# Attention softmax: negative scale folded into the query gain, minimum in place of maximum, prompt probability transposes all evacuated on the scalar engine

A Trainium2 kernel in raw Bass, reviewed for correctness before it was run.

## The reference

~~~python
import jax, jax.numpy as jnp
from jax import lax
import numpy as np
D_MODEL = 1024
BATCH = 1
SEQ = 512
DEPTH = 2
DEC_BATCH = 1
DEC_SEQ = 64
PAST_LEN = 1024
CHUNK = 64
Q_BLOCK = 128
N_HEADS = 8
QK_NOPE = 64
QK_ROPE = 32
QK_HEAD = QK_NOPE + QK_ROPE
V_HEAD = 64
Q_LORA = 256
KV_LORA = 128
ROPE_THETA = 10000.0
ATTN_WIDTH = N_HEADS * V_HEAD
GMLP_GROUPS = 8
GMLP_GROUP_DIM = 64
GMLP_WIDTH = GMLP_GROUPS * GMLP_GROUP_DIM
GMLP_CHUNK = 128
MIX_WIDTH = ATTN_WIDTH + GMLP_WIDTH
IN_COLS = Q_LORA + KV_LORA + QK_ROPE + 2 * GMLP_WIDTH
SPLITS = (Q_LORA, Q_LORA + KV_LORA, Q_LORA + KV_LORA + QK_ROPE,
          Q_LORA + KV_LORA + QK_ROPE + GMLP_WIDTH)
D_FF = ((-(-8 * D_MODEL // 3) + 255) // 256) * 256
EPS = 1e-6
NEG_INF = -1e30
kernel_name = 'hybrid_mla_gmlp_stream_step'
def rms_norm(x, g):
    xf = x.astype(jnp.float32)
    y = xf * lax.rsqrt(jnp.mean(jnp.square(xf), axis=-1, keepdims=True) + EPS)
    return (y * g.astype(jnp.float32)).astype(x.dtype)
def layer_norm(x, g, b):
    xf = x.astype(jnp.float32)
    mu = jnp.mean(xf, axis=-1, keepdims=True)
    xc = xf - mu
    y = xc * lax.rsqrt(jnp.mean(jnp.square(xc), axis=-1, keepdims=True) + EPS)
    return (y * g.astype(jnp.float32) + b.astype(jnp.float32)).astype(x.dtype)
def rope_angles(pos):
    half = QK_ROPE // 2
    inv = ROPE_THETA ** (-jnp.arange(half, dtype=jnp.float32) / half)
    ang = pos.astype(jnp.float32)[:, None] * inv[None, :]
    return jnp.cos(ang), jnp.sin(ang)
def apply_rope(x, cos, sin):
    half = QK_ROPE // 2
    xf = x.astype(jnp.float32)
    x1, x2 = xf[..., :half], xf[..., half:]
    return jnp.concatenate([x1 * cos - x2 * sin, x1 * sin + x2 * cos], axis=-1).astype(x.dtype)
def attend_block(qb, qpos_b, k, v, kpos):
    s = jnp.einsum('bqhe,bkhe->bhqk', qb, k, preferred_element_type=jnp.float32) * (QK_HEAD ** -0.5)
    vis = (kpos[None, :] // CHUNK) <= (qpos_b[:, None] // CHUNK)
    s = jnp.where(vis[None, None], s, NEG_INF)
    p = jax.nn.softmax(s, axis=-1)
    return jnp.einsum('bhqk,bkhd->bqhd', p.astype(v.dtype), v)
def block_causal_attention(q, k, v, qpos, kpos):
    B, S, H, E = q.shape
    if S <= Q_BLOCK:
        return attend_block(q, qpos, k, v, kpos)
    nb = S // Q_BLOCK
    qb = q.reshape(B, nb, Q_BLOCK, H, E).transpose(1, 0, 2, 3, 4)
    ob = lax.map(lambda a: attend_block(a[0], a[1], k, v, kpos), (qb, qpos.reshape(nb, Q_BLOCK)))
    return ob.transpose(1, 0, 2, 3, 4).reshape(B, S, H, V_HEAD)
def spatial_gating(u, v, ln_g, ln_b, w_s, b_s):
    B, S, _ = u.shape
    L = min(S, GMLP_CHUNK)
    nc = S // L
    ug = jax.nn.gelu(u).reshape(B, S, GMLP_GROUPS, GMLP_GROUP_DIM)
    vn = layer_norm(jax.nn.gelu(v).reshape(B, S, GMLP_GROUPS, GMLP_GROUP_DIM), ln_g, ln_b)
    idx = jnp.arange(L)
    causal = (idx[:, None] // CHUNK) >= (idx[None, :] // CHUNK)
    ws = jnp.where(causal[None], w_s[:, :L, :L], 0.0)
    mixed = jnp.einsum('gij,bcjgd->bcigd', ws, vn.reshape(B, nc, L, GMLP_GROUPS, GMLP_GROUP_DIM))
    mixed = mixed + b_s[:, :L].T[None, None, :, :, None]
    out = ug * mixed.reshape(B, S, GMLP_GROUPS, GMLP_GROUP_DIM)
    return out, vn.reshape(B, S, GMLP_WIDTH)
def hybrid_layer(x, pos, ckv_past, kr_past, p):
    B, S, _ = x.shape
    h = rms_norm(x, p['g_mix'])
    z = h @ p['w_in']
    q_lat, c_kv, k_r, u, v = jnp.split(z, SPLITS, axis=-1)
    cos, sin = rope_angles(pos)
    q = (rms_norm(q_lat, p['g_q_lora']) @ p['w_q_up']).reshape(B, S, N_HEADS, QK_HEAD)
    q_nope = rms_norm(q[..., :QK_NOPE], p['g_qn'])
    q_rope = apply_rope(rms_norm(q[..., QK_NOPE:], p['g_qr']), cos[:, None, :], sin[:, None, :])
    q = jnp.concatenate([q_nope, q_rope], axis=-1)
    c_kv = rms_norm(c_kv, p['g_kv_lora'])
    k_r = apply_rope(rms_norm(k_r, p['g_kr']), cos, sin)
    if ckv_past is None:
        ckv_all, kr_all, kpos = c_kv, k_r, pos
    else:
        ckv_all = jnp.concatenate([ckv_past, c_kv], axis=1)
        kr_all = jnp.concatenate([kr_past, k_r], axis=1)
        kpos = jnp.arange(ckv_all.shape[1])
    T = ckv_all.shape[1]
    kv = (ckv_all @ p['w_kv_up']).reshape(B, T, N_HEADS, QK_NOPE + V_HEAD)
    k_nope = rms_norm(kv[..., :QK_NOPE], p['g_kn'])
    v_att = kv[..., QK_NOPE:]
    k = jnp.concatenate([k_nope, jnp.broadcast_to(kr_all[:, :, None, :], (B, T, N_HEADS, QK_ROPE))], axis=-1)
    o_att = block_causal_attention(q, k, v_att, pos, kpos)
    o_gm, v_rows = spatial_gating(u, v, p['gm_ln_g'], p['gm_ln_b'], p['gm_w_s'], p['gm_b_s'])
    merged = jnp.concatenate([rms_norm(o_att, p['g_out_att']).reshape(B, S, ATTN_WIDTH),
                              rms_norm(o_gm, p['g_out_gm']).reshape(B, S, GMLP_WIDTH)], axis=-1)
    x = x + merged @ p['w_o']
    h2 = rms_norm(x, p['g_ffn'])
    x = x + (jax.nn.silu(h2 @ p['w_gate']) * (h2 @ p['w_up'])) @ p['w_down']
    return x, c_kv, k_r, v_rows
def setup_inputs(seed: int = 0) -> dict:
    key = jax.random.key(seed)
    ks = jax.random.split(key, 26)
    def nrm(k, shape, scale):
        return scale * jax.random.normal(k, shape, jnp.float32)
    def gain(k, shape):
        return 1.0 + 0.02 * jax.random.normal(k, shape, jnp.float32)
    return {
        'x_prompt': nrm(ks[0], (BATCH, SEQ, D_MODEL), 1.0),
        'x_sample': nrm(ks[1], (DEC_BATCH, DEC_SEQ, D_MODEL), 1.0),
        'cache_ckv': nrm(ks[2], (DEPTH, DEC_BATCH, PAST_LEN, KV_LORA), 1.0),
        'cache_krope': nrm(ks[3], (DEPTH, DEC_BATCH, PAST_LEN, QK_ROPE), 1.0),
        'g_mix': gain(ks[4], (DEPTH, D_MODEL)),
        'w_in': nrm(ks[5], (DEPTH, D_MODEL, IN_COLS), D_MODEL ** -0.5),
        'g_q_lora': gain(ks[6], (DEPTH, Q_LORA)),
        'w_q_up': nrm(ks[7], (DEPTH, Q_LORA, N_HEADS * QK_HEAD), Q_LORA ** -0.5),
        'g_qn': gain(ks[8], (DEPTH, QK_NOPE)),
        'g_qr': gain(ks[9], (DEPTH, QK_ROPE)),
        'g_kv_lora': gain(ks[10], (DEPTH, KV_LORA)),
        'g_kr': gain(ks[11], (DEPTH, QK_ROPE)),
        'w_kv_up': nrm(ks[12], (DEPTH, KV_LORA, N_HEADS * (QK_NOPE + V_HEAD)), KV_LORA ** -0.5),
        'g_kn': gain(ks[13], (DEPTH, QK_NOPE)),
        'gm_ln_g': gain(ks[14], (DEPTH, GMLP_GROUPS, GMLP_GROUP_DIM)),
        'gm_ln_b': nrm(ks[15], (DEPTH, GMLP_GROUPS, GMLP_GROUP_DIM), 0.02),
        'gm_w_s': nrm(ks[16], (DEPTH, GMLP_GROUPS, GMLP_CHUNK, GMLP_CHUNK), GMLP_CHUNK ** -0.5),
        'gm_b_s': 1.0 + nrm(ks[17], (DEPTH, GMLP_GROUPS, GMLP_CHUNK), 0.1),
        'g_out_att': gain(ks[18], (DEPTH, N_HEADS, V_HEAD)),
        'g_out_gm': gain(ks[19], (DEPTH, GMLP_GROUPS, GMLP_GROUP_DIM)),
        'w_o': nrm(ks[20], (DEPTH, MIX_WIDTH, D_MODEL), MIX_WIDTH ** -0.5),
        'g_ffn': gain(ks[21], (DEPTH, D_MODEL)),
        'w_gate': nrm(ks[22], (DEPTH, D_MODEL, D_FF), D_MODEL ** -0.5),
        'w_up': nrm(ks[23], (DEPTH, D_MODEL, D_FF), D_MODEL ** -0.5),
        'w_down': nrm(ks[24], (DEPTH, D_FF, D_MODEL), D_FF ** -0.5),
    }
def reference(x_prompt, x_sample, cache_ckv, cache_krope, g_mix, w_in, g_q_lora, w_q_up,
              g_qn, g_qr, g_kv_lora, g_kr, w_kv_up, g_kn, gm_ln_g, gm_ln_b, gm_w_s, gm_b_s,
              g_out_att, g_out_gm, w_o, g_ffn, w_gate, w_up, w_down):
    past = cache_ckv.shape[2]
    pos_p = jnp.arange(x_prompt.shape[1])
    pos_s = past + jnp.arange(x_sample.shape[1])
    yp, ys = x_prompt, x_sample
    ckv_p, kr_p, ckv_s, kr_s, gv_s = [], [], [], [], []
    for l in range(DEPTH):
        p = {'g_mix': g_mix[l], 'w_in': w_in[l], 'g_q_lora': g_q_lora[l], 'w_q_up': w_q_up[l],
             'g_qn': g_qn[l], 'g_qr': g_qr[l], 'g_kv_lora': g_kv_lora[l], 'g_kr': g_kr[l],
             'w_kv_up': w_kv_up[l], 'g_kn': g_kn[l], 'gm_ln_g': gm_ln_g[l], 'gm_ln_b': gm_ln_b[l],
             'gm_w_s': gm_w_s[l], 'gm_b_s': gm_b_s[l], 'g_out_att': g_out_att[l],
             'g_out_gm': g_out_gm[l], 'w_o': w_o[l], 'g_ffn': g_ffn[l], 'w_gate': w_gate[l],
             'w_up': w_up[l], 'w_down': w_down[l]}
        yp, c, r, _ = hybrid_layer(yp, pos_p, None, None, p)
        ckv_p.append(c)
        kr_p.append(r)
        ys, c, r, gv = hybrid_layer(ys, pos_s, cache_ckv[l], cache_krope[l], p)
        ckv_s.append(c)
        kr_s.append(r)
        gv_s.append(gv)
    return (yp, ys, jnp.stack(ckv_p), jnp.stack(kr_p), jnp.stack(ckv_s), jnp.stack(kr_s), jnp.stack(gv_s))
_drawn_inputs = setup_inputs
def setup_inputs(seed=0):
    import zlib
    import numpy as np
    out = dict(_drawn_inputs(seed))
    spreads = {}
    factors = {'g_q_lora': 3.794,
     'g_qn': 3.848,
     'g_qr': 8.0,
     'g_kr': 2.697,
     'g_kn': 4.231,
     'gm_ln_g': 2.796,
     'gm_ln_b': 2.779,
     'g_out_att': 3.657,
     'g_out_gm': 3.891,
     'g_ffn': 3.585}
    for name, (base, spread) in spreads.items():
        noise = np.random.default_rng([zlib.crc32(name.encode()), seed]).standard_normal(out[name].shape)
        drawn = base * np.exp(spread * noise) if base else spread * noise
        out[name] = __import__('jax').numpy.asarray(drawn.astype(out[name].dtype))
    for name, factor in factors.items():
        out[name] = (out[name] * factor).astype(out[name].dtype)
    return out
~~~

## The kernel before

This version passed the check below.

Parts that the change does not touch are left out, as marked.

~~~python
from contextlib import ExitStack
import numpy as np
import concourse.bass as bass
from concourse import mybir
D_MODEL, SEQ, DEC, DEPTH, PAST = 1024, 512, 64, 2, 1024
HEADS, NOPE, ROPE, VDIM = 8, 64, 32, 64
QK = NOPE + ROPE
Q_LORA, KV_LORA = 256, 128
GROUPS, GDIM = 8, 64
WIDTH = GROUPS * GDIM
D_FF = 2816
CHUNK = 64
EPS = 1e-6
SCALE = float(QK) ** -0.5
NEG_INF = -1e30
THETA = 10000.0
P = 128
TOK = SEQ + DEC
HALF = TOK // 2
KT = D_MODEL // P
TILE_AT = [0, 128, 256, 384, TOK - P]
NT = len(TILE_AT)
PT_ = SEQ // P
CACHE_TILES = PAST // P
S_KEYS = PAST + DEC
ALL_KEYS = S_KEYS + SEQ
KV_KR = KV_LORA + ROPE
BLOCK = 2048
COLS = BLOCK // KT
FPAIRS = D_FF // COLS
BODIES = (FPAIRS - 1) // 2
# ... lines 32 to 34 left out
ALU = mybir.AluOpType
ACT = mybir.ActivationFunctionType
AX = mybir.AxisListType
G_MIX, G_FFN, G_QL, G_BS, G_OUT = 0, 16, 32, 36, 52
G_QN, G_KN = 68, 70
G_BS_S = 72
G_ROWS = 88
# ... lines 42 to 44 left out
class Ring:
    def __init__(self):
        self.units, self.values, self.done = [], {}, 0
    def before(self):
        return self.units[-8].freed if len(self.units) >= 8 else None
    def add(self, sem, with_last=False):
        if not with_last:
# ... lines 52 to 56 left out
    def skip(self):
        self.units.append(Unit(len(self.units), self.done, None, self.before()))
    def repeat(self, first, times):
        body = self.units[first:]
        size = len(body)
        sem = body[0].freed[0]
        assert size % 8 == 0 and all(u.freed[0] == sem for u in body)
        per = len({u.freed[1] for u in body})
        for t in range(1, times):
# ... lines 66 to 75 left out
class Slots:
    def __init__(self):
        self.raw, self.n_split, self.last = [], 0, {}
    def load(self, split=True):
        self.raw.append(self.n_split if split else None)
        self.n_split += split
        return len(self.raw) - 1
# ... lines 83 to 96 left out
S_TILES, P_TILES = prep_tiles()
PREPS = len(S_TILES) + len(P_TILES)
SPREADS = CACHE_TILES + PT_
S_SPANS = [(0, 512), (512, 512), (1024, 64)]
S_TRANS = [(0, 4), (4, 4), (8, 1)]
HEAD_PAIRS = HEADS // 2
P_STEPS = [(i, h, n) for i, n in ((0, 4), (1, 2), (2, 1), (3, 1)) for h in range(0, HEADS, n)]
STEPS = HEAD_PAIRS + len(P_STEPS)
O_PARTS = [(PT_ * WIDTH, HEAD_PAIRS)] + [(i * WIDTH, HEADS) for i in range(PT_)]
SQUARED = {"o0": 1, "g0": 2, "g1": 3, "g2": 4, "o1": 5, "g3": 7, "o2": 9, "g4": 10, "o3": 17}
ASKED = {"o0": 3, "g0": 4, "g1": 5, "g2": 7, "o1": 8, "g3": 9, "o2": 11, "g4": 12, "o3": 19}
APPLIED = {"o0": 6, "o1": 11, "o2": 14, "o3": 21}
assert list(SQUARED) == list(ASKED)
W_O_HIGH = (12, 14)
MERGED = [KT, 4, 5, 6, 7, 0, 1, 2, 3]
SMALL, EARLY_GAINS, LATE_GAINS = 8, 3, 8
ROOTS = (["r1", "kv", "q", "ln"] + [f"b{n}" for n in range(PREPS)]
# ... lines 114 to 116 left out
def build_plan():
# ... lines 118 to 122 left out
    for l in range(DEPTH):
        L = {}
# ... lines 125 to 138 left out
        spreads = SPREADS * l
        def prep(out, todo, steps):
            nonlocal spreads
            for n in steps:
                if n < len(todo):
                    what, tile = todo[n]
                    spreads += what == "k" and tile != CACHE_TILES
                    out.append({"what": what, "tile": tile, "seq": len(L["preps"]), "spreads": spreads,
                                "up": (ring.add("qz_out" if what == "q" else "k_out"),
# ... lines 148 to 157 left out
        L["mix"] = [ring.add("mix_out") for _ in range(5)]
        L["s_steps"] = steps = [{} for _ in range(HEAD_PAIRS)]
        for n in range(HEAD_PAIRS + 2):
            if n >= HEAD_PAIRS:
                prep(L["p_preps"], P_TILES, [n - HEAD_PAIRS])
            if n < HEAD_PAIRS:
                steps[n]["s"] = [ring.add("s_exp") for _ in S_SPANS]
            if 1 <= n <= HEAD_PAIRS:
                steps[n - 1]["t"] = [ring.add("pt_dve"), ring.add("pt_act"), ring.add("pt_dve")]
            if n >= 2:
                steps[n - 2]["o"] = ring.add("o_out")
        prep(L["p_preps"], P_TILES, range(2, len(P_TILES) + 2))
        slots.used(L["wq"], L["p_preps"][-3]["up"][1])
        slots.used(L["wkv"], L["p_preps"][-1]["up"][1])
        L["p_steps"] = steps = [{} for _ in P_STEPS]
        for n in range(len(P_STEPS) + 3):
            if n < len(P_STEPS):
                steps[n]["s"] = ring.add("s_exp")
            if 2 <= n < len(P_STEPS) + 2:
                steps[n - 2]["t"] = ring.add("pt_act" if n % 2 == 0 else "pt_dve")
            if n >= 3:
                steps[n - 3]["o"] = ring.add("o_out")
        L["mt"] = {k: ring.add("merged_out") for k in MERGED}
        L["w_o"] = [slots.load() for _ in range(4)]
        if len(ring.units) % 2:
            ring.skip()
        L["wo"] = [[ring.add("wo_added", with_last=h > 0) for h in range(2)] for _ in range(KT)]
        for j, n in enumerate(L["w_o"]):
            slots.used(n, L["wo"][2 * j + 1][1])
        def pair_units(n, between=lambda: None):
            out = []
            for f in range(2):
                out.append([ring.add("ffn_out", with_last=h > 0) for h in range(2)])
                if f == 0:
                    between()
# ... lines 193 to 219 left out
def trunk(nc, a, out):
    ring, slots, gains_units, xt_units, plan, y_units = build_plan()
    sems = ExitStack()
    with sems:
        place_at = {}
        def place(name, shape, dtype, at):
            size = 4 * int(np.prod(shape[1:]))
            place_at[name] = (at, at + size)
            assert at % 32 == 0 and at + size <= nc.sbuf_top, (name, at, size)
            return nc.alloc_sbuf_tensor_at(name, shape, dtype, offset=at)
        at = -(-nc.sbuf_base // 32) * 32
# ... lines 231 to 336 left out
        ps = sems.enter_context(nc.psum_tensor("ps", [P, 8, 512], F32))
        S = {}
        def sem(name):
            S[name] = sems.enter_context(nc.semaphore(name))
# ... lines 341 to 387 left out
        def _(sp):
# ... lines 389 to 418 left out
            for l, L in enumerate(plan):
# ... lines 420 to 433 left out
                for n, src in zip(L["ffn_in"], (gate_src, up_src)):
                    load(n, by_k(n, COLS), src[0])
                if l + 1 < DEPTH:
                    small(l + 1)
                n0 = L["body_slots"][0]
# ... lines 439 to 454 left out
            sp.wait_ge(y_stored, 16 * NT)
            sp.wait_ge(rows_stored, 16 * 4 * DEPTH)
            sp.wait_ge(v_stored, 16 * DEPTH)
        @block.gpsimd
        def _(pool):
            chain = [0]
            def link(ins):
                chain[0] += 1
                ins.then_inc(pool_chain, 1)
# ... lines 464 to 475 left out
                    n = m * KT + k + 1
                    pool.wait_ge(squared, n)
                    if k:
                        pool.wait_ge(summed, n - 1)
                        ins = pool.tensor_tensor(sumsq[:, :], sumsq[:, :], gate[:, k % 2, :], ALU.add)
                    else:
                        ins = pool.tensor_copy(sumsq[:, :], gate[:, 0, :])
                    ins.then_inc(summed, 1)
            pool.memset(g_in[:, :], 0.0).then_inc(g_zeroed, 1)
            link(pool.memset(ident[:, :], 0.0))
            pool.affine_select(out=ident[:, :], in_=ident[:, :], compare_op=ALU.not_equal, fill=1.0, base=0,
                               pattern=[[-1, P]], channel_multiplier=1).then_inc(ident_ready, 1)
            pool.memset(ones[:, :], 1.0)
            pool.memset(ms[:, :], 1.0)
            pool.memset(mhalf[:, :], -0.5)
            pool.memset(gq[:, :], 1.0).then_inc(const_ready, 1)
            pool.wait_ge(const_ready, 1)
            for l, L in enumerate(plan):
                w_low(L["w_in"][0])
                sum_squares(2 * l, range(KT))
                w_low(L["w_in"][1], KT * KV_KR)
                root(l, "r1", NT)
                w_low(L["w_in"][2])
                root(l, "kv", 2 * NT)
                pool.wait_ge(ckv_normed, l + 1)
                if l == 0:
                    pool.wait_ge(trig_loaded, 16 * NT)
                h = ROPE // 2
                x1, x2 = kvz[:, :, KV_LORA:KV_LORA + h], kvz[:, :, KV_LORA + h:KV_KR]
                c, s = trig[:, :, 0:h], trig[:, :, h:ROPE]
                t1, t2 = kvsq[:, :, 0:h], kvsq[:, :, h:2 * h]
                link(pool.tensor_tensor(t1, x1, c, ALU.mult))
                link(pool.tensor_tensor(t2, x2, s, ALU.mult))
                link(pool.tensor_tensor(kr_n[:, :, 0:h], t1, t2, ALU.subtract))
                link(pool.tensor_tensor(t1, x1, s, ALU.mult))
                link(pool.tensor_tensor(t2, x2, c, ALU.mult))
                pool.tensor_tensor(kr_n[:, :, h:ROPE], t1, t2, ALU.add).then_inc(kr_turned, 1)
                w_low(L["w_in"][3])
# ... lines 514 to 518 left out
                def prep(t):
# ... lines 520 to 524 left out
                    if tile != CACHE_TILES:
                        if seq >= 4:
                            filled(pool, L["preps"][seq - 4]["turn"][1])
                        src = cache_kr[:, tile, :] if tile < CACHE_TILES else kr_n[:, tile - CACHE_TILES - 1, :]
                        pool.tensor_copy(tm[:, seq % 4, :, NOPE:QK],
                                         src.unsqueeze(1).to_broadcast([P, HEADS, ROPE])).then_inc(kr_spread, 1)
                    root(l, f"b{seq}", HEADS, nope.start)
# ... lines 532 to 578 left out
        def _(act):
# ... lines 580 to 607 left out
            def high_part(k, gcol):
                act.activation(hs_hi[:, k, :], xT[:, k, :], ACT.Copy, scale=gT[:, gcol + k:gcol + k + 1]
                               ).then_inc(hs_hi_done, 1)
            def square(m, k):
# ... lines 612 to 614 left out
            for l, L in enumerate(plan):
# ... lines 616 to 627 left out
                def prep_first(t):
# ... lines 629 to 635 left out
                    if t["what"] == "q":
# ... lines 637 to 640 left out
                        for e, u in enumerate(t["up"]):
                            filled(act, u)
                            src = bank(u, cols=4 * QK).rearrange("p (h c) -> p h c", c=QK)
                            act.activation(sq[:, seq % 2, 4 * e:4 * e + 4, :], src, ACT.Square,
                                           scale=r_q[:, tile:tile + 1])
                            act.activation(tm[:, seq % 4, 4 * e:4 * e + 4, :], src, ACT.Copy,
                                           scale=r_q[:, tile:tile + 1]).then_inc(S["qz_out"], 1)
                        return
                    uk, uv = t["up"]
                    rows = slice(0, key_tile(tile)[1])
                    src = bank(uk, rows).rearrange("p (h c) -> p h c", c=NOPE)
                    filled(act, uk)
                    act.activation(sq[rows, seq % 2, :, 0:NOPE], src, ACT.Square)
                    act.activation(tm[rows, seq % 4, :, 0:NOPE], src, ACT.Copy).then_inc(S["k_out"], 1)
                    filled(act, uv)
                    dst = v_s[rows, tile, :] if tile <= CACHE_TILES else v_p[:, tile - CACHE_TILES - 1, :]
                    act.activation(dst, bank(uv, rows), ACT.Copy).then_inc(S["v_out"], 1)
                def prep_turned(t):
                    tile, u = t["tile"], t["turn"][1]
                    filled(act, u)
                    src = ps[0:QK, u.bank, :].rearrange("p (h c) -> p h c", h=4)
                    if t["what"] == "q":
                        act.wait_ge(gq_ready, 2)
                        scale = gq[0:QK, l:l + 1]
                        if tile == PT_:
                            dst, src = qT_s[:, 4:8, :], src[:, :, DEC:P]
                        else:
                            dst = qT_p[:, 4:8, tile * P:(tile + 1) * P]
                    else:
                        scale = 1.0
                        c, w = key_tile(tile)
                        src = src[:, :, 0:w]
                        dst = kT_s[:, 4:8, c:c + w] if tile <= CACHE_TILES else kT_p[:, 4:8, c - S_KEYS:c - S_KEYS + w]
                    act.activation(dst, src, ACT.Copy, scale=scale).then_inc(S["qkt_act"], 1)
                def preps_run(todo, steps):
                    for n in steps:
                        if n < len(todo):
                            prep_first(todo[n])
# ... lines 679 to 682 left out
                for m in range(2):
                    for h in range(2):
# ... lines 685 to 688 left out
                        act.activation(qlatT[:, m, cols], bank(u, cols=HALF), ACT.Copy,
                                       scale=gT[:, G_QL + 2 * l + m:G_QL + 2 * l + m + 1]).then_inc(S["qlat_out"], 1)
                w_high(L["w_in"][2])
                w_high(L["w_in"][3])
                act.wait_ge(r_ready, 2 * l + 1)
                for j, (name, dst) in enumerate((("v0", gv), ("v1", gv), ("u0", ug), ("u1", ug))):
# ... lines 695 to 699 left out
                    for t in range(NT):
                        u = L[name][t]
                        filled(act, u)
                        act.activation(dst[:, t, (j % 2) * COLS:(j % 2 + 1) * COLS], bank(u, cols=COLS),
                                       ACT.Gelu_apprx_tanh, scale=r_tok[:, t:t + 1]).then_inc(S["gelu_out"], 1)
                    if j < 2:
                        w_high(L["w_in"][4 + j])
# ... lines 707 to 721 left out
                act.wait_ge(vn_done, l + 1)
                act.dma_start(out["gmlp_v_sample"][l, 0], gv[DEC:P, PT_, :]).then_inc(v_stored, 16)
                def sample_pt(n):
                    u = L["s_steps"][n]["t"][1]
                    filled(act, u)
                    if n >= 2:
                        filled(act, L["s_steps"][n - 2]["o"])
                    act.activation(pT[:, n % 2, 4:8, :], bank(u).rearrange("p (j c) -> p j c", j=4),
                                   ACT.Copy).then_inc(S["pt_act"], 1)
                for n, st in enumerate(L["s_steps"]):
                    act.wait_ge(nm_ready, STEPS * l + n + 1)
                    if n >= 2:
                        filled(act, L["s_steps"][n - 2]["t"][-1])
                    for e, ((c, w), u) in enumerate(zip(S_SPANS, st["s"])):
                        act.activation(p_sb[:, n % 2, c:c + w], bank(u, cols=w), ACT.Exp, bias=nm[:, n % 4, 0:1],
                                       scale=SCALE, accum_out=lsum[:, n % 4, e:e + 1]).then_inc(S["s_exp"], 1)
                    if n >= 1:
                        sample_pt(n - 1)
                preps_run(L["p_preps"], [0])
                sample_pt(HEAD_PAIRS - 1)
                preps_run(L["p_preps"], range(1, len(P_TILES) + 2))
                def part_square(name):
                    g = int(name[1])
                    if name[0] == "g":
                        if g == 0:
                            emptied(act, L["mix"][-1])
                        act.activation(wide_g[:, g * WIDTH:(g + 1) * WIDTH], ug[:, g, :], ACT.Square).then_inc(gm_squared, 1)
                        return
                    if g == 0:
                        filled(act, L["p_preps"][-1]["turn"][1])
                        act.wait_ge(tile_normed, PREPS * (l + 1))
                        emptied(act, L["s_steps"][-1]["o"])
                    else:
                        last = max(m for m, step in enumerate(P_STEPS) if step[0] == g - 1)
                        emptied(act, L["p_steps"][last]["o"])
                    if g >= 2:
                        act.wait_ge(ms_ready, root_no(l, f"o{g - 2}"))
                    c, n = O_PARTS[g]
                    act.activation(wide_o[:, g % 2, 0:n * VDIM], o_tm[:, c:c + n * VDIM], ACT.Square
                                   ).then_inc(o_squared, 1)
                def prompt_pt(m):
                    if m % 2:
                        return
                    i, _, nh = P_STEPS[m]
                    u = L["p_steps"][m]["t"]
                    filled(act, u)
                    if m >= 2:
                        filled(act, L["p_steps"][m - 2]["o"])
                    w = nh * (i + 1)
                    act.activation(pT[:, 0, 0:w, :], bank(u, cols=w * P).rearrange("p (j c) -> p j c", j=w),
                                   ACT.Copy).then_inc(S["pt_act"], 1)
                for m, (i, _, nh) in enumerate(P_STEPS):
                    st = L["p_steps"][m]
                    act.wait_ge(nm_ready, STEPS * l + HEAD_PAIRS + m + 1)
                    if m >= 2:
                        filled(act, L["p_steps"][m - 2]["t"])
                    w = (i + 1) * P
                    for e in range(nh):
                        ins = act.activation(p_sb[:, m % 2, e * w:(e + 1) * w], ps[:, st["s"].bank, e * w:(e + 1) * w],
                                             ACT.Exp, bias=nm[:, m % 4, e:e + 1], scale=SCALE,
                                             accum_out=lsum[:, m % 4, e:e + 1])
                    ins.then_inc(S["s_exp"], 1)
                    if m >= 2:
                        prompt_pt(m - 2)
                    for name in SQUARED:
                        if SQUARED[name] == m:
                            part_square(name)
                    if m in W_O_HIGH:
                        w_high(L["w_o"][W_O_HIGH.index(m)])
                prompt_pt(len(P_STEPS) - 2)
                prompt_pt(len(P_STEPS) - 1)
                part_square(f"o{PT_}")
                for k in MERGED:
                    if k == KT:
                        emptied(act, L["mt"][KT])
# ... lines 797 to 800 left out
                    g = G_OUT + 8 * l + k
                    act.activation(hs_hi[:, k, 0:SEQ], bank(u), ACT.Copy, scale=gT[:, g:g + 1]).then_inc(m_hi, 1)
                for k in range(KT):
                    if k in (2, 4, 6):
# ... lines 805 to 845 left out
        def _(dve):
            chain = [0]
            def link(ins):
                chain[0] += 1
                ins.then_inc(dve_chain, 1)
                dve.wait_ge(dve_chain, chain[0])
            def root(l, name, n, rows, scale, ins_in=None):
                src = ms[rows, 0:n] if ins_in is None else ins_in
                dve.tensor_scalar(ms[rows, 0:n], src, scale, EPS, ALU.mult, ALU.add).then_inc(ms_ready, 1)
                dve.wait_ge(rs_ready, root_no(l, name))
            def low(dst, src, gain, hi):
                return dve.scalar_tensor_tensor(out=dst, in0=src, scalar=gain, in1=hi.bitcast(F32), op0=ALU.mult,
                                                op1=ALU.subtract)
            ALL = slice(0, P)
            def gains(j, c0, c1):
                u = gains_units[j]
                filled(dve, u)
                dve.tensor_copy(gT[:, c0:c1], bank(u)[:, c0:c1]).then_inc(S["gains_turned"], 1)
            for t in range(NT):
                u = xt_units[t][0]
                if t == PT_:
                    gains(0, 0, G_BS)
                filled(dve, u)
                w = P if t < PT_ else DEC
                dve.tensor_copy(xT[:, 0:4, t * P:t * P + w], bank(u).rearrange("p (k c) -> p k c", k=4)[:, :, 0:w]
                                ).then_inc(S["x_turned_dve"], 1)
            gains(1, G_BS, G_ROWS)
            emptied(dve, gains_units[1])
            dve.wait_ge(const_ready, 1)
            dve.tensor_tensor(gq[0:NOPE, 0:DEPTH], gT[0:NOPE, G_QN:G_QN + DEPTH], gT[0:NOPE, G_KN:G_KN + DEPTH],
                              ALU.mult).then_inc(gq_ready, 2)
            def low_part(m, k, gcol):
                dve.wait_ge(hs_hi_done, m * KT + k + 1)
                low(hs_lo[:, k, :], xT[:, k, :], gT[:, gcol + k:gcol + k + 1], hs_hi[:, k, :]).then_inc(hs_lo_done, 1)
            def r_by_token(l, name, u, no):
                filled(dve, u)
                dve.tensor_scalar(ms[:, 0:NT], bank(u, cols=NT), 1.0 / D_MODEL, EPS, ALU.mult, ALU.add
                                  ).then_inc(S["sumsq_out"], 1)
                emptied(dve, u)
                dve.tensor_copy(ms[:, 0:NT], ms[:, 0:NT]).then_inc(ms_ready, 1)
                dve.wait_ge(rs_ready, root_no(l, name))
                dve.tensor_copy(r_tok[:, 0:NT], rs[:, 0:NT]).then_inc(r_ready, 1)
                dve.wait_ge(r_ready, no)
            for l, L in enumerate(plan):
                if l == 0:
                    for k in range(KT):
                        low_part(0, k, G_MIX)
                r_by_token(l, "r1", L["ss1"], 2 * l + 1)
                for t in range(NT):
                    u = L["kv"][t]
                    filled(dve, u)
                    dve.tensor_scalar(kvz[:, t, :], bank(u, cols=KV_KR), r_tok[:, t:t + 1], None, ALU.mult
                                      ).then_inc(S["kv_out"], 1)
                emptied(dve, L["kv"][-1])
                link(dve.tensor_tensor(kvsq[:, :, :], kvz[:, :, :], kvz[:, :, :], ALU.mult))
                dve.tensor_reduce(ms[:, 0:NT], kvsq[:, :, 0:KV_LORA], AX.X, ALU.add)
                link(dve.tensor_reduce(ms[:, NT:2 * NT], kvsq[:, :, KV_LORA:KV_KR], AX.X, ALU.add))
                link(dve.tensor_scalar(ms[:, 0:NT], ms[:, 0:NT], ROPE / KV_LORA, None, ALU.mult))
                root(l, "kv", 2 * NT, ALL, 1.0 / ROPE)
                link(dve.tensor_tensor(kvz[:, :, 0:KV_LORA], kvz[:, :, 0:KV_LORA],
                                       rs[:, 0:NT].unsqueeze(2).to_broadcast([P, NT, KV_LORA]), ALU.mult))
                link(dve.tensor_tensor(kvz[:, :, KV_LORA:KV_KR], kvz[:, :, KV_LORA:KV_KR],
                                       rs[:, NT:2 * NT].unsqueeze(2).to_broadcast([P, NT, ROPE]), ALU.mult))
                dve.wait_ge(layer_loaded, 16 * SMALL * (l + 1))
# ... lines 910 to 923 left out
                dve.tensor_tensor(trig_q[:, :, 1, h:ROPE], trig[:, :, 0:h],
                                  g[:, h:ROPE].unsqueeze(1).to_broadcast([P, NT, h]), ALU.mult)
                link(dve.tensor_tensor(r_q[:, 0:NT], r_tok[:, 0:NT], r_tok[:, 0:NT], ALU.mult))
                filled(dve, L["ssq"])
                dve.tensor_tensor(ms[:, 0:NT], bank(L["ssq"], cols=NT), r_q[:, 0:NT], ALU.mult).then_inc(S["sumsq_out"], 1)
# ... lines 929 to 955 left out
                def prep_asked(t):
                    seq, tile = t["seq"], t["tile"]
                    nope, rope = prep_cols(t)
                    if t["what"] == "q":
                        emptied(dve, t["up"][1])
                        dve.tensor_reduce(ms[:, rope], sq[:, seq % 2, :, NOPE:QK], AX.X, ALU.add)
                        dve.tensor_reduce(ms[:, nope], sq[:, seq % 2, :, 0:NOPE], AX.X, ALU.add).then_inc(sq_free, 1)
                        dve.wait_ge(sq_free, PREPS * l + seq + 1)
                        dve.tensor_scalar(ms[:, nope], ms[:, nope], 1.0 / NOPE, EPS, ALU.mult, ALU.add)
# ... lines 965 to 968 left out
                    rows = slice(0, key_tile(tile)[1])
                    dve.tensor_reduce(ms[rows, nope], sq[rows, seq % 2, :, 0:NOPE], AX.X, ALU.add).then_inc(sq_free, 1)
                    if tile == CACHE_TILES:
                        filled(dve, L["preps"][seq - 4]["turn"][1])
# ... lines 973 to 998 left out
                def prep_turned(t):
# ... lines 1000 to 1002 left out
                    if t["what"] == "q":
                        if tile == PT_:
                            dst, src = qT_s[:, 0:4, :], src[:, :, DEC:P]
                        else:
                            dst = qT_p[:, 0:4, tile * P:(tile + 1) * P]
                        dve.tensor_scalar(dst, src, gq[0:QK, l:l + 1], None, ALU.mult).then_inc(S["qkt_dve"], 1)
                    else:
                        c, w = key_tile(tile)
                        src = src[:, :, 0:w]
                        dst = kT_s[:, 0:4, c:c + w] if tile <= CACHE_TILES else kT_p[:, 0:4, c - S_KEYS:c - S_KEYS + w]
                        dve.tensor_copy(dst, src).then_inc(S["qkt_dve"], 1)
                def preps_run(todo, steps, between=lambda n: None):
                    for n in steps:
                        if n < len(todo):
                            prep_asked(todo[n])
# ... lines 1018 to 1022 left out
                def v_affine(n):
                    row = {3: 0, 6: 1}.get(n)
                    if row is None:
                        return
                    ins = dve.tensor_tensor(gv[:, :, :], gv[:, :, :], ln_gb[:, row:row + 1, :].to_broadcast([P, NT, WIDTH]),
# ... lines 1028 to 1031 left out
                for g2 in range(4):
                    u = L["mix"][g2]
                    filled(dve, u)
                    for e in range(2):
                        g = 2 * g2 + e
                        dst = ug[:, 0:PT_, g * GDIM:(g + 1) * GDIM]
                        ins = dve.scalar_tensor_tensor(
                            out=dst, in0=ps[:, u.bank, e * 256:(e + 1) * 256].rearrange("p (t d) -> p t d", t=PT_),
                            scalar=gT[:, G_BS + GROUPS * l + g:G_BS + GROUPS * l + g + 1], in1=dst, op0=ALU.add, op1=ALU.mult)
                    ins.then_inc(S["mix_out"], 1)
                u = L["mix"][4]
                filled(dve, u)
                for g in range(GROUPS):
                    dst = ug[DEC:P, PT_, g * GDIM:(g + 1) * GDIM]
                    ins = dve.scalar_tensor_tensor(
                        out=dst, in0=ps[DEC:P, u.bank, g * GDIM:(g + 1) * GDIM],
                        scalar=gT[DEC:P, G_BS_S + GROUPS * l + g:G_BS_S + GROUPS * l + g + 1], in1=dst,
                        op0=ALU.add, op1=ALU.mult)
                ins.then_inc(S["mix_out"], 1)
                dve.wait_ge(v_stored, 16 * (l + 1))
                for n in range(HEAD_PAIRS + 2):
                    if n >= HEAD_PAIRS:
                        preps_run(L["p_preps"], [n - HEAD_PAIRS])
                    if n < HEAD_PAIRS:
                        st = L["s_steps"][n]
                        for e, ((c, w), u) in enumerate(zip(S_SPANS, st["s"])):
                            filled(dve, u)
                            ins = dve.tensor_reduce(mx[:, e:e + 1], bank(u, cols=w), AX.X, ALU.max)
                        link(ins)
                        link(dve.tensor_reduce(mx[:, 3:4], mx[:, 0:3], AX.X, ALU.max))
                        dve.tensor_scalar(nm[:, n % 4, 0:1], mx[:, 3:4], -SCALE, None, ALU.mult).then_inc(nm_ready, 1)
                    if 1 <= n <= HEAD_PAIRS:
                        m = n - 1
                        for j in (0, 2):
                            u = L["s_steps"][m]["t"][j]
                            filled(dve, u)
                            if m >= 2 and not j:
                                filled(dve, L["s_steps"][m - 2]["o"])
                            first, count = S_TRANS[j]
                            rows = slice(0, P if j < 2 else DEC)
                            dve.tensor_copy(pT[rows, m % 2, first:first + count, :],
                                            bank(u, rows, count * P).rearrange("p (j c) -> p j c", j=count)
                                            ).then_inc(S["pt_dve"], 1)
                    if n >= 2:
                        m = n - 2
                        emptied(dve, L["s_steps"][m]["s"][-1])
                        link(dve.tensor_reduce(linv[:, m % 2, 0:1], lsum[:, m % 4, 0:3], AX.X, ALU.add))
                        link(dve.reciprocal(linv[:, m % 2, 0:1], linv[:, m % 2, 0:1]))
                        u = L["s_steps"][m]["o"]
                        filled(dve, u)
                        dve.tensor_scalar(o_s[:, m, :], bank(u, cols=VDIM), linv[:, m % 2, 0:1], None, ALU.mult
                                          ).then_inc(S["o_out"], 1)
                preps_run(L["p_preps"], range(2, len(P_TILES) + 2))
                def part_asked(name):
# ... lines 1086 to 1090 left out
                    else:
                        c, n = slice(g * GROUPS, (g + 1) * GROUPS), GROUPS
                        squares = wide_g[:, g * WIDTH:(g + 1) * WIDTH]
                        dve.wait_ge(gm_squared, NT * l + g + 1)
                    link(dve.tensor_reduce(ms[:, c], squares.rearrange("p (n d) -> p n d", d=VDIM), AX.X, ALU.add))
                    dve.tensor_scalar(ms[:, c], ms[:, c], 1.0 / VDIM, EPS, ALU.mult, ALU.add).then_inc(ms_ready, 1)
                def part_applied(name):
                    dve.wait_ge(rs_ready, root_no(l, name))
                    g = int(name[1])
                    c, n = O_PARTS[g]
                    o = o_tm[:, c:c + n * VDIM].rearrange("p (n d) -> p n d", d=VDIM)
                    dve.tensor_tensor(o, o, rs[:, part_cols(g)].unsqueeze(2).to_broadcast([P, n, VDIM]), ALU.mult
                                      ).then_inc(o_normed, 1)
                for n in range(len(P_STEPS) + 3):
                    if n < len(P_STEPS):
                        i, _, nh = P_STEPS[n]
                        u = L["p_steps"][n]["s"]
                        w = (i + 1) * P
                        sc = ps[:, u.bank, 0:nh * w].rearrange("p (h c) -> p h c", h=nh)
                        filled(dve, u)
                        link(dve.memset(ps[0:CHUNK, u.bank, 0:nh * w].rearrange("p (h c) -> p h c", h=nh)[:, :, w - CHUNK:w],
                                        NEG_INF))
                        link(dve.tensor_reduce(mx[:, 0:nh], sc, AX.X, ALU.max))
                        dve.tensor_scalar(nm[:, n % 4, 0:nh], mx[:, 0:nh], -SCALE, None, ALU.mult).then_inc(nm_ready, 1)
                    if 2 <= n < len(P_STEPS) + 2 and n % 2:
                        m = n - 2
                        i, _, nh = P_STEPS[m]
                        u = L["p_steps"][m]["t"]
                        filled(dve, u)
                        if m >= 2:
                            filled(dve, L["p_steps"][m - 2]["o"])
                        w = nh * (i + 1)
                        dve.tensor_copy(pT[:, 1, 0:w, :], bank(u, cols=w * P).rearrange("p (j c) -> p j c", j=w)
                                        ).then_inc(S["pt_dve"], 1)
                    if n >= 3:
                        m = n - 3
                        i, h0, nh = P_STEPS[m]
                        emptied(dve, L["p_steps"][m]["s"])
                        link(dve.reciprocal(linv[:, m % 2, 0:nh], lsum[:, m % 4, 0:nh]))
                        u = L["p_steps"][m]["o"]
                        filled(dve, u)
                        c = i * WIDTH + h0 * VDIM
                        dve.tensor_tensor(o_tm[:, c:c + nh * VDIM].rearrange("p (h d) -> p h d", h=nh),
                                          bank(u, cols=nh * VDIM).rearrange("p (h d) -> p h d", h=nh),
                                          linv[:, m % 2, 0:nh].unsqueeze(2).to_broadcast([P, nh, VDIM]), ALU.mult
                                          ).then_inc(S["o_out"], 1)
                    for name in ASKED:
                        if ASKED[name] == n:
                            part_asked(name)
# ... lines 1140 to 1143 left out
                for j, k in enumerate(MERGED):
                    u = L["mt"][k]
                    if k == KT:
                        g = G_OUT + 8 * l
                        filled(dve, u)
                        dve.tensor_tensor(ms_sb[:, :, :], bank(u).rearrange("p (k c) -> p k c", k=KT),
                                          gT[:, g:g + KT].unsqueeze(2).to_broadcast([P, KT, DEC]), ALU.mult
                                          ).then_inc(S["merged_out"], 1)
                        dve.wait_ge(m_hi, (KT + 1) * l + j + 1)
# ... lines 1153 to 1156 left out
                    dve.wait_ge(m_hi, (KT + 1) * l + j + 1)
                    low(hs_lo[:, k, 0:SEQ], bank(u), gT[:, g:g + 1], hs_hi[:, k, 0:SEQ]).then_inc(S["merged_out"], 1)
                def add_to_x(m, u):
                    x = halves(xT[:, m, :])
# ... lines 1161 to 1215 left out
        def _(pe):
# ... lines 1217 to 1243 left out
            gains(1, P, LATE_GAINS)
            pe.wait_ge(const_ready, 1)
            def by_token(u, t, k_w, n, cols):
                c = TILE_AT[t]
# ... lines 1248 to 1254 left out
                return ins
            def by_feature(units, k_w, at, step, count, x_hi, x_lo, ready=None, order=None):
                order = order or range(count)
                for k in order:
# ... lines 1259 to 1279 left out
            for l, L in enumerate(plan):
# ... lines 1281 to 1338 left out
                def prep_turn(t):
# ... lines 1340 to 1344 left out
                    for e, u in enumerate(t["turn"]):
# ... lines 1346 to 1348 left out
                        ins.then_inc(full, 1)
                def preps_run(todo, steps):
                    for n in steps:
                        if n < len(todo):
# ... lines 1353 to 1546 left out
OUTS = [("y_prompt", (1, SEQ, D_MODEL)), ("y_sample", (1, DEC, D_MODEL)), ("ckv_prompt", (DEPTH, 1, SEQ, KV_LORA)),
        ("krope_prompt", (DEPTH, 1, SEQ, ROPE)), ("ckv_sample", (DEPTH, 1, DEC, KV_LORA)),
        ("krope_sample", (DEPTH, 1, DEC, ROPE)), ("gmlp_v_sample", (DEPTH, 1, DEC, WIDTH))]
def kernel(**inputs):
# ... lines 1551 to 1559 left out
    a = {name: nc.dram_tensor("in_" + name, x.shape, F32, kind="ExternalInput").ap() for name, x in arrays.items()}
    out = {name: nc.dram_tensor("out_" + name, shape, F32, kind="ExternalOutput").ap() for name, shape in OUTS}
# ... lines 1562 to 1565 left out
~~~

## The change

The query gain `gq` now carries `-SCALE`, so the score matmuls produce negated, already scaled scores. A minimum over them is directly the bias for the exponential, which removes one vector instruction per step and a dependent wait. The scalar engine evaluates `Exp` with `scale=-1.0`, and the mask becomes `+1e30`. The transposed prompt probabilities, previously split between two engines by step parity, are now all copied out of PSUM by the scalar engine, which leaves the vector engine to the reductions and output scaling.

~~~diff
--- before.py
+++ after.py
@@ -11,9 +11,9 @@
 D_FF = 2816
 CHUNK = 64
 EPS = 1e-6
 SCALE = float(QK) ** -0.5
-NEG_INF = -1e30
+MASKED = 1e30
 THETA = 10000.0
 P = 128
 TOK = SEQ + DEC
 HALF = TOK // 2
@@ -173,9 +173,9 @@
         for n in range(len(P_STEPS) + 3):
             if n < len(P_STEPS):
                 steps[n]["s"] = ring.add("s_exp")
             if 2 <= n < len(P_STEPS) + 2:
-                steps[n - 2]["t"] = ring.add("pt_act" if n % 2 == 0 else "pt_dve")
+                steps[n - 2]["t"] = ring.add("pt_act")
             if n >= 3:
                 steps[n - 3]["o"] = ring.add("o_out")
         L["mt"] = {k: ring.add("merged_out") for k in MERGED}
         L["w_o"] = [slots.load() for _ in range(4)]
@@ -487,9 +487,9 @@
                                pattern=[[-1, P]], channel_multiplier=1).then_inc(ident_ready, 1)
             pool.memset(ones[:, :], 1.0)
             pool.memset(ms[:, :], 1.0)
             pool.memset(mhalf[:, :], -0.5)
-            pool.memset(gq[:, :], 1.0).then_inc(const_ready, 1)
+            pool.memset(gq[:, :], -SCALE).then_inc(const_ready, 1)
             pool.wait_ge(const_ready, 1)
             for l, L in enumerate(plan):
                 w_low(L["w_in"][0])
                 sum_squares(2 * l, range(KT))
@@ -659,9 +659,9 @@
                     tile, u = t["tile"], t["turn"][1]
                     filled(act, u)
                     src = ps[0:QK, u.bank, :].rearrange("p (h c) -> p h c", h=4)
                     if t["what"] == "q":
-                        act.wait_ge(gq_ready, 2)
+                        act.wait_ge(gq_ready, 1)
                         scale = gq[0:QK, l:l + 1]
                         if tile == PT_:
                             dst, src = qT_s[:, 4:8, :], src[:, :, DEC:P]
                         else:
@@ -733,9 +733,9 @@
                     if n >= 2:
                         filled(act, L["s_steps"][n - 2]["t"][-1])
                     for e, ((c, w), u) in enumerate(zip(S_SPANS, st["s"])):
                         act.activation(p_sb[:, n % 2, c:c + w], bank(u, cols=w), ACT.Exp, bias=nm[:, n % 4, 0:1],
-                                       scale=SCALE, accum_out=lsum[:, n % 4, e:e + 1]).then_inc(S["s_exp"], 1)
+                                       scale=-1.0, accum_out=lsum[:, n % 4, e:e + 1]).then_inc(S["s_exp"], 1)
                     if n >= 1:
                         sample_pt(n - 1)
                 preps_run(L["p_preps"], [0])
                 sample_pt(HEAD_PAIRS - 1)
@@ -759,17 +759,15 @@
                     c, n = O_PARTS[g]
                     act.activation(wide_o[:, g % 2, 0:n * VDIM], o_tm[:, c:c + n * VDIM], ACT.Square
                                    ).then_inc(o_squared, 1)
                 def prompt_pt(m):
-                    if m % 2:
-                        return
                     i, _, nh = P_STEPS[m]
                     u = L["p_steps"][m]["t"]
                     filled(act, u)
                     if m >= 2:
                         filled(act, L["p_steps"][m - 2]["o"])
                     w = nh * (i + 1)
-                    act.activation(pT[:, 0, 0:w, :], bank(u, cols=w * P).rearrange("p (j c) -> p j c", j=w),
+                    act.activation(pT[:, m % 2, 0:w, :], bank(u, cols=w * P).rearrange("p (j c) -> p j c", j=w),
                                    ACT.Copy).then_inc(S["pt_act"], 1)
                 for m, (i, _, nh) in enumerate(P_STEPS):
                     st = L["p_steps"][m]
                     act.wait_ge(nm_ready, STEPS * l + HEAD_PAIRS + m + 1)
@@ -777,9 +775,9 @@
                         filled(act, L["p_steps"][m - 2]["t"])
                     w = (i + 1) * P
                     for e in range(nh):
                         ins = act.activation(p_sb[:, m % 2, e * w:(e + 1) * w], ps[:, st["s"].bank, e * w:(e + 1) * w],
-                                             ACT.Exp, bias=nm[:, m % 4, e:e + 1], scale=SCALE,
+                                             ACT.Exp, bias=nm[:, m % 4, e:e + 1], scale=-1.0,
                                              accum_out=lsum[:, m % 4, e:e + 1])
                     ins.then_inc(S["s_exp"], 1)
                     if m >= 2:
                         prompt_pt(m - 2)
@@ -871,10 +869,10 @@
                                 ).then_inc(S["x_turned_dve"], 1)
             gains(1, G_BS, G_ROWS)
             emptied(dve, gains_units[1])
             dve.wait_ge(const_ready, 1)
-            dve.tensor_tensor(gq[0:NOPE, 0:DEPTH], gT[0:NOPE, G_QN:G_QN + DEPTH], gT[0:NOPE, G_KN:G_KN + DEPTH],
-                              ALU.mult).then_inc(gq_ready, 2)
+            dve.scalar_tensor_tensor(out=gq[0:NOPE, 0:DEPTH], in0=gT[0:NOPE, G_QN:G_QN + DEPTH], scalar=-SCALE,
+                                     in1=gT[0:NOPE, G_KN:G_KN + DEPTH], op0=ALU.mult, op1=ALU.mult).then_inc(gq_ready, 1)
             def low_part(m, k, gcol):
                 dve.wait_ge(hs_hi_done, m * KT + k + 1)
                 low(hs_lo[:, k, :], xT[:, k, :], gT[:, gcol + k:gcol + k + 1], hs_hi[:, k, :]).then_inc(hs_lo_done, 1)
             def r_by_token(l, name, u, no):
@@ -1055,12 +1053,11 @@
                     if n < HEAD_PAIRS:
                         st = L["s_steps"][n]
                         for e, ((c, w), u) in enumerate(zip(S_SPANS, st["s"])):
                             filled(dve, u)
-                            ins = dve.tensor_reduce(mx[:, e:e + 1], bank(u, cols=w), AX.X, ALU.max)
+                            ins = dve.tensor_reduce(mx[:, e:e + 1], bank(u, cols=w), AX.X, ALU.min)
                         link(ins)
-                        link(dve.tensor_reduce(mx[:, 3:4], mx[:, 0:3], AX.X, ALU.max))
-                        dve.tensor_scalar(nm[:, n % 4, 0:1], mx[:, 3:4], -SCALE, None, ALU.mult).then_inc(nm_ready, 1)
+                        dve.tensor_reduce(nm[:, n % 4, 0:1], mx[:, 0:3], AX.X, ALU.min).then_inc(nm_ready, 1)
                     if 1 <= n <= HEAD_PAIRS:
                         m = n - 1
                         for j in (0, 2):
                             u = L["s_steps"][m]["t"][j]
@@ -1108,21 +1105,10 @@
                         w = (i + 1) * P
                         sc = ps[:, u.bank, 0:nh * w].rearrange("p (h c) -> p h c", h=nh)
                         filled(dve, u)
                         link(dve.memset(ps[0:CHUNK, u.bank, 0:nh * w].rearrange("p (h c) -> p h c", h=nh)[:, :, w - CHUNK:w],
-                                        NEG_INF))
-                        link(dve.tensor_reduce(mx[:, 0:nh], sc, AX.X, ALU.max))
-                        dve.tensor_scalar(nm[:, n % 4, 0:nh], mx[:, 0:nh], -SCALE, None, ALU.mult).then_inc(nm_ready, 1)
-                    if 2 <= n < len(P_STEPS) + 2 and n % 2:
-                        m = n - 2
-                        i, _, nh = P_STEPS[m]
-                        u = L["p_steps"][m]["t"]
-                        filled(dve, u)
-                        if m >= 2:
-                            filled(dve, L["p_steps"][m - 2]["o"])
-                        w = nh * (i + 1)
-                        dve.tensor_copy(pT[:, 1, 0:w, :], bank(u, cols=w * P).rearrange("p (j c) -> p j c", j=w)
-                                        ).then_inc(S["pt_dve"], 1)
+                                        MASKED))
+                        dve.tensor_reduce(nm[:, n % 4, 0:nh], sc, AX.X, ALU.min).then_inc(nm_ready, 1)
                     if n >= 3:
                         m = n - 3
                         i, h0, nh = P_STEPS[m]
                         emptied(dve, L["p_steps"][m]["s"])
~~~

## The check

The check is the build for the chip, then a run in the instruction-level simulator with its race detector on. The run must end, and the outputs must be finite and agree with the reference within bounds. The ways it can end:

A. it passes
B. a data race: two accesses to the same memory (SBUF, PSUM or DRAM) that nothing orders, a PSUM bank conflict among them
C. a semaphore race: a wait that different increments can meet, or an increment or clear that is not ordered with a wait and can change what the wait sees
D. deadlock or hang: instructions wait on each other for ever, whether the build finds the cycle, the simulator stops, or the run times out
E. NaN or inf turns up in an output or on the way
F. wrong values: finite, but they differ from the reference by more than the check allows
G. a read of memory that was never written or still holds another tile's data, or an access out of bounds
H. the build refuses the kernel: no space, an operand or instruction that the hardware rules do not allow, or a check of the builder such as low-precision accumulation
I. the chip stops the program with an error

## The review, before the run

**Sign and scale.** Scores are now s' = -SCALE·q·k. The bias is min(s'), which equals -max(SCALE·q·k). `Exp` with `scale=-1.0` then computes exp(SCALE·q·k - max), the old value. `MASKED` lies on rows 0–63 and the last 64 columns of each head. It never wins the minimum, and exp(-1e30 + nm) is 0. No row is fully masked, because the first 64 columns of step i=0 stay visible.

**`gq`.** Pool fills it with `-SCALE` and raises `const_ready`. DVE waits on that, then overwrites rows 0–63 with -SCALE·g_qn·g_kn, so rope rows 64–95 keep `-SCALE`. The increment and the ACT wait move together from 2 to 1. DVE reads `gq` much later, after several `link` waits behind that write. Both `in0` and `in1` start at partition 0.

**Ring counts.** There are 2+4+8+8 = 22 prompt steps. Each now adds one `pt_act` unit in step order. ACT calls `prompt_pt(m-2)` for m=2..21, then 20 and 21, giving 22 increments in the same order. The four sample increments precede them. `pt_dve` keeps two per sample step. The unit total is unchanged, so banks and the later parity `skip` do not move.

**Deadlock.** `o[n-3]` on PE needs `prompt_pt(n-3)`, which ACT runs in iteration n-1. That iteration needs `s[n-1]`, `t[n-3]`, `o[n-5]` and `nm` of n-1, all issued earlier. Reuse eight units back is also behind: `s[n]` takes `t[n-5]`'s bank, freed in ACT iteration n-3, and `t[n-2]` takes `o[n-6]`'s. The square at m=5 waits for `o[1]`, whose `t[1]` ACT copied at m=3. At m=9 it waits for `o[5]` (copied at 7), and at m=17 for `o[13]` (copied at 15). `o4` comes after both trailing copies.

**`pT` slot 1 changes writer.** From m=2 on, `filled(act, L["p_steps"][m - 2]["o"])` protects the slot. Steps 0 and 1 have no such wait, and sample steps 2 and 3 used these slots, partly written by DVE. `part_square("o0")` at ACT m=1 executes `emptied(act, L["s_steps"][-1]["o"])`, before `prompt_pt(0)` at m=2 and `prompt_pt(1)` at m=3. That implies PE has finished reading. In the next layer DVE has already waited for `o[21]`, which follows ACT's write. Widths are at most 4 blocks, one bank.

**`nm`, `lsum`, `p_sb`.** `nm` slot n%4 is rewritten after iteration n-1 did `emptied(dve, L["p_steps"][m]["s"])` for step n-4. `lsum` slot m%4 is read by a linked reciprocal before `nm_ready` for m. `p_sb` still waits for `t[m-2]`. The masking memset is still linked before the reduction that reads it, and ACT reads that bank only after `nm_ready`.

**Least trusted place: `mx` in the sample loop.** Before, the reduction reading `mx[:, 0:3]` was linked. Now it writes `nm` and goes unlinked. At n=1 the first reduction overwrites `mx[:, 0:1]` with only a PE wait between. At n=1→2 the waits on `t[0]` and `s[2]` do not cover the latest read either. From n=2 on, the `linv` links cover it.

This is a write after a read on one in-order engine. The reader consumes three columns before the writer starts its pass, and the writer stores only after reducing its bank. The Trainium skill's "VectorE: DVE Perf Modes" reports stale data for a consumer reading an earlier result without a wait, which is the opposite direction. The read-after-write through `mx` is still covered by `link(ins)`. A strict detector could object, but program order protects this direction.

**Build and numerics.** The output shapes of the new reductions match their destinations, everything shown is fp32, and the immediate scalar is an ordinary operand form. Moving the scale ahead of the matmul changes rounding only.

Chances: A 77%, B 12%, C 1%, D 3%, E 1%, F 2%, G 1%, H 2%, I 1%.

Forecast: A.

## The result

The version failed with a data race.

~~~text
RaceCondition: Single-core race (core 0)
WRITE(mx_106) without proper synchronization with prior op READ(mx_106) which is DVE instruction #122, but this WRITE is only synchronized with DVE instructions through #121.
Prior Instruction I-2343 : DVE TensorReduce wait:S[dve_chain]>=12 out=[dt.float32@nm_107_set:[[32, 128], [1, 1]]] in=[dt.float32@mx_106_set:[[8, 128], [1, 3]]] op=AluOpType.min axis=AxisListType.X  update:S[nm_ready]++1
Current Instruction I-2345 : DVE TensorReduce wait:S[full]>=99 out=[dt.float32@mx_106_set:[[8, 128], [1, 1]]] in=[dt.float32@ps_set+1024:[[4096, 128], [1, 512]]] op=AluOpType.min axis=AxisListType.X 
~~~

## The repair

A later version passed the same check. Against the failing version:

~~~diff
--- before.py
+++ after.py
@@ -1048,21 +1048,21 @@
                 ins.then_inc(S["mix_out"], 1)
                 dve.wait_ge(v_stored, 16 * (l + 1))
                 for n in range(HEAD_PAIRS + 2):
                     if n >= HEAD_PAIRS:
                         preps_run(L["p_preps"], [n - HEAD_PAIRS])
                     if n < HEAD_PAIRS:
                         st = L["s_steps"][n]
                         for e, ((c, w), u) in enumerate(zip(S_SPANS, st["s"])):
                             filled(dve, u)
-                            ins = dve.tensor_reduce(mx[:, e:e + 1], bank(u, cols=w), AX.X, ALU.min)
+                            ins = dve.tensor_reduce(mx[:, 4 * (n % 2) + e:4 * (n % 2) + e + 1], bank(u, cols=w), AX.X, ALU.min)
                         link(ins)
-                        dve.tensor_reduce(nm[:, n % 4, 0:1], mx[:, 0:3], AX.X, ALU.min).then_inc(nm_ready, 1)
+                        dve.tensor_reduce(nm[:, n % 4, 0:1], mx[:, 4 * (n % 2):4 * (n % 2) + 3], AX.X, ALU.min).then_inc(nm_ready, 1)
                     if 1 <= n <= HEAD_PAIRS:
                         m = n - 1
                         for j in (0, 2):
                             u = L["s_steps"][m]["t"][j]
                             filled(dve, u)
                             if m >= 2 and not j:
                                 filled(dve, L["s_steps"][m - 2]["o"])
                             first, count = S_TRANS[j]
                             rows = slice(0, P if j < 2 else DEC)
~~~

## Why

**The fault.** In the sample-attention loop on DVE, three reductions write `mx[:, 0:3]`, and one further reduction reads those columns. In the passing version that reader was `link(dve.tensor_reduce(mx[:, 3:4], mx[:, 0:3], AX.X, ALU.max))`. Its `link` raised `dve_chain` and made DVE wait for it before going on. The unlinked `tensor_scalar` after it read only `mx[:, 3:4]`, which the next step's first three reductions do not write.

The change merged the two into `dve.tensor_reduce(nm[:, n % 4, 0:1], mx[:, 0:3], AX.X, ALU.min).then_inc(nm_ready, 1)`. The reader of `mx[:, 0:3]` now raises only `nm_ready`, which ACT waits on. No printed DVE line waits for it. The removed `link` had also guarded the reuse of `mx`.

**How the message arises.** The trip can be counted from the text.
- The prior instruction's output is `nm_107_set` with no offset, so `n % 4` is 0. With four sample steps that means n=0.
- It waits for `dve_chain>=12`. Layer 0's prompt loop alone adds 22 linked memsets, so the layer is 0.
- At n=0 neither `if 1 <= n <= HEAD_PAIRS` nor `if n >= 2` is true. The next data instruction is therefore the n=1 reduction with e=0, which writes `mx[:, 0:1]`.

That writer waits only for `full>=99`, a count raised by PE. The last wait on a DVE instruction was `link(ins)`, raised by the third reduction of n=0, which fits "#121". The reader is #122. The write is thus ordered after #121 but not after the read.

The PE wait gives no roundabout order. Each ring unit waits for the unit eight places earlier to be freed, so the first unit of s[1] does not wait for the exponentials of s[0].

By the same reading, n=1 to n=2 is also open. By the ring's rule the first unit of s[2] waits for the second exponential of step 0, and the two `pT` copies between raise no `dve_chain` wait. The run stopped at the first report and does not confirm this. From the n=2 trip on, the `linv` links follow the reader and close the gap.

**The repair.** Both changed lines are needed. Together they give even steps columns 0–2 and odd steps columns 4–6 of `mx`. The tool's `[[8, 128], ...]` shows rows of eight columns, so both halves fit.

The n=1 writes no longer touch what n=0 reads. The same half is next written at n+2. Before that write, DVE has passed step n+1's `link(ins)`, which waits on a DVE instruction issued after the reader of step n. The checker counts order by DVE instruction number, so that wait covers the reader.

This is a real ordering by a wait that already existed, with no added wait. It does not hide the access from the check.

**What is acquitted.** The repair leaves the following as they were, and the later version passed with them:
- the negative gain in `gq`, `scale=-1.0` and `MASKED`;
- the `gq_ready` count;
- `pt_act` for every prompt step and ACT's writes to `pT[:, m % 2, ...]`.

The prompt loop no longer uses `mx`.

Making DVE wait for `nm_ready` after the merged reduction should also close the race, at the price of a stall (not run).

## On a chip

Nothing shown measures harm from this order of accesses on a chip. The Trainium skill's page "VectorE: DVE Perf Modes" measures stale data for an unwaited same-engine read after a write, whereas this is a write after a read. By the code, the three-column read is issued before a 512-column reduction whose single result follows its input, so harm looks unlikely, but that is inference.

## The review in hindsight

The review found the exact place and trips, named it the least trusted, and wrote that "the first reduction overwrites `mx[:, 0:1]` with only a PE wait between". It then chose A and gave B 12%.

The step that went wrong is "A strict detector could object, but program order protects this direction." It assumed that DVE issue order counts as ordering for the check. The check asks for two accesses "that nothing orders", and the printed code before the change does not lean on issue order at this place. The replaced reader was wrapped in `link`, and so are many other dependent DVE pairs, as with `linv` and `kvsq`.

The measurement it cited from the skill page is of a read after a write. It gives no assurance for the other direction, so it could not close the suspicion. The rest of the review's safe findings stand, since the later version passed with those parts unchanged.

## What to carry to other kernels

When two instructions are merged and a wait goes away, list every hazard that wait covered, including the next trip's overwrite of the buffer the removed instruction read. Being on the same in-order engine did not count as ordering for this race detector between two DVE instructions: a write after a read on DVE needed a wait that reaches the reader, or an explicit drain after it. Alternating two halves of a small scratch tile can let an existing wait one trip later do that job without a new wait; check that it waits on something issued after the reader on that engine.
